# A change to a kernel

A Trainium2 kernel in Tile. Each change is traced through the code before it is run; then its result is given, and at the end why.

## The inputs

From the reference program:

~~~python
D_MODEL = 1024
BATCH = 1
SEQ = 1024
DEPTH = 1
D_MIX = D_MODEL
GDN_HEADS = 4
GDN_HEAD_DIM = 128
GDN_WIDTH = GDN_HEADS * GDN_HEAD_DIM
POOL_WINDOWS = (2, 4, 8, 16)
POOL_GROUPS = len(POOL_WINDOWS)
POOL_WIDTH = D_MIX - GDN_WIDTH
POOL_GROUP_DIM = POOL_WIDTH // POOL_GROUPS
CONV_K = 4
CHUNK = 64
D_FF = ((8 * D_MODEL // 3 + 255) // 256) * 256
D_IN = 4 * GDN_WIDTH + 2 * GDN_HEADS + POOL_WIDTH
N_MOD = 9
EPS = 1e-6
kernel_name = "hybrid_gdn_pool_macaron_adaln"
_drawn_inputs = setup_inputs
def setup_inputs(seed: int = 0) -> dict:
    key = jax.random.key(seed)
    ks = jax.random.split(key, 24)
    f32 = jnp.float32
    L, D = DEPTH, D_MODEL
    def nrm(k, shape, scale):
        return jax.random.normal(k, shape, f32) * scale
    def gain(k, shape):
        return 1.0 + 0.02 * jax.random.normal(k, shape, f32)
    dt = jnp.exp(jax.random.uniform(ks[11], (L, GDN_HEADS), f32, np.log(1e-3), np.log(1e-1)))
    return {
        "x": nrm(ks[0], (BATCH, SEQ, D), 1.0),
        "c": nrm(ks[1], (BATCH, D), 1.0),
        "w_ada": nrm(ks[2], (L, D, N_MOD * D), 0.5 * D ** -0.5),
        "b_ada": nrm(ks[3], (L, N_MOD * D), 0.01),
        "norm_ffn1": gain(ks[4], (L, D)),
        "ffn1_gate": nrm(ks[5], (L, D, D_FF), D ** -0.5),
        "ffn1_up": nrm(ks[6], (L, D, D_FF), D ** -0.5),
        "ffn1_down": nrm(ks[7], (L, D_FF, D), D_FF ** -0.5),
        "norm_mix": gain(ks[8], (L, D)),
        "w_in": nrm(ks[9], (L, D, D_IN), D ** -0.5),
        "conv_w": nrm(ks[10], (L, CONV_K, 3 * GDN_WIDTH), CONV_K ** -0.5),
        "a_log": jnp.log(jax.random.uniform(ks[12], (L, GDN_HEADS), f32, 1.0, 16.0)),
        "dt_bias": dt + jnp.log(-jnp.expm1(-dt)),
        "gdn_norm": gain(ks[13], (L, GDN_HEAD_DIM)),
        "pool_w": nrm(ks[14], (L, POOL_GROUPS, POOL_GROUP_DIM, POOL_GROUP_DIM), POOL_GROUP_DIM ** -0.5),
        "pool_scale": gain(ks[15], (L, POOL_WIDTH)),
        "w_out": nrm(ks[16], (L, D_MIX, D), D_MIX ** -0.5),
        "norm_ffn2": gain(ks[17], (L, D)),
        "ffn2_gate": nrm(ks[18], (L, D, D_FF), D ** -0.5),
        "ffn2_up": nrm(ks[19], (L, D, D_FF), D ** -0.5),
        "ffn2_down": nrm(ks[20], (L, D_FF, D), D_FF ** -0.5),
        "final_norm": gain(ks[21], (D,)),
    }
def setup_inputs(seed=0):
    import zlib
    import numpy as np
    out = dict(_drawn_inputs(seed))
    spreads = {}
    factors = {'b_ada': 5.518,
     'norm_ffn1': 8.0,
     'norm_mix': 8.0,
     'a_log': 2.745,
     'gdn_norm': 38.744,
     'pool_scale': 28.714,
     'norm_ffn2': 40.699,
     'final_norm': 7.84}
    for name, (base, spread) in spreads.items():
        noise = np.random.default_rng([zlib.crc32(name.encode()), seed]).standard_normal(out[name].shape)
        drawn = base * np.exp(spread * noise) if base else spread * noise
        out[name] = __import__('jax').numpy.asarray(drawn.astype(out[name].dtype))
    for name, factor in factors.items():
        out[name] = (out[name] * factor).astype(out[name].dtype)
    return out
~~~

## The kernel

This version passes the check below. Parts that the changes do not touch are left out, as marked.

~~~python
from contextlib import ExitStack
import concourse.bass as bass
import concourse.tile as tile
from concourse import mybir
from concourse._compat import with_exitstack
from concourse.masks import make_identity
F32 = mybir.dt.float32
F32R = mybir.dt.float32r
AF = mybir.ActivationFunctionType
ALU = mybir.AluOpType
AX = mybir.AxisListType
P = 128
D = 1024
T = 1024
HT = 512
KT = D // P
DFF = 2816
NH = 4
NBH = 4
EPS = 1e-6
NPAIR = DFF // (2 * P)
NS = NPAIR - 1
SLOTS = ("p1", "p2", "p5", "p6", "p3", "p7", "q4")
WINDOWS = (2, 4, 8, 16)
class Order:
    HOP = 0.2
    SAME = 0.13
    TABLE = 1.3
    def __init__(self, **free):
        self.left = dict(free)
        self.flags, self.tasks, self.events = set(), [], []
        self.busy = {"PE": 0.0, "V": 0.0, "S": 0.0, "G": 0.0, "D": 0.0}
        self.table, self.seq, self.t = None, 0, 0.0
    def spawn(self, gen, rank):
        self.seq += 1
        self.tasks.append({"gen": gen, "rank": rank, "seq": self.seq, "ready": self.t, "ask": None, "last": None, "end": self.t})
        return self.tasks[-1]
    def put(self, what, n=1):
        self.events.append((self.t, "put", what, n))
    def set(self, key):
        self.events.append((self.t, "set", key, 0))
# ... lines 42 to 57 left out
        elif what in self.busy:
            task["ready"] = max(end, task["end"] + (self.HOP if what != task["last"] else 0.0 if what == "PE" else self.SAME))
    def run(self):
# ... lines 61 to 63 left out
        while self.tasks:
# ... lines 65 to 71 left out
            for task in self.tasks:
# ... lines 73 to 77 left out
                elif a[0] == "flag":
                    if a[1] not in self.flags:
                        continue
                    key = (task["ready"], task["rank"], task["seq"], task)
                elif a[0] == "wait":
                    key = (task["ready"], task["rank"], task["seq"], task)
                else:
# ... lines 85 to 100 left out
            if a[0] == "need":
                self.left[a[1]] -= a[2]
                self.step(task, at, at)
            elif a[0] in ("flag", "wait"):
                self.step(task, at, at)
            else:
# ... lines 107 to 119 left out
):
# ... lines 121 to 123 left out
        def __init__(self, engine, key):
            self.engine, self.key = engine, key
        def __getattr__(self, name):
            f = getattr(self.engine, name)
            def g(*args, **kwargs):
                ins = f(*args, **kwargs)
                return tc.keep_in_program_order(ins) if self.key in pinned else ins
            return g
    V, S, G, PE = Pin(nc.vector, "V"), Pin(nc.scalar, "S"), Pin(nc.gpsimd, "G"), Pin(nc.tensor, "PE")
    uid = [0]
    def nm(s):
        uid[0] += 1
        return f"{s}_{uid[0]}"
    const = ctx.enter_context(tc.tile_pool(name="const", bufs=1))
    apool = ctx.enter_context(tc.tile_pool(name="apool", bufs=1))
    hpool = ctx.enter_context(tc.tile_pool(name="hpool", bufs=1))
    gpool = ctx.enter_context(tc.tile_pool(name="gpool", bufs=1))
    rawp = ctx.enter_context(tc.tile_pool(name="rawp", bufs=4))
    splitp = ctx.enter_context(tc.tile_pool(name="splitp", bufs=6))
    work = ctx.enter_context(tc.tile_pool(name="work", bufs=2))
    small = ctx.enter_context(tc.tile_pool(name="small", bufs=4))
    psum = ctx.enter_context(tc.tile_pool(name="psum", bufs=2, space=bass.MemoryType.PSUM))
    dram = ctx.enter_context(tc.tile_pool(name="dram", bufs=1, space=bass.MemoryType.DRAM))
    def bank(tag="mm"):
        bufs = {"mm": 2, "aux": 3, "rec": 1, "po": 2}[tag]
        return psum.tile([P, HT], F32, tag=tag, bufs=bufs, name=nm(tag))
    def pm():
        return work.tile([P, HT], F32, tag="pm", bufs=4, name=nm("pm"))
    def cvt(n=HT):
        return work.tile([P, n], F32, tag="cv", bufs=4, padded_shape=[P, 528], name=nm("cv"))
    def gtile(i, dt=F32):
        return gpool.tile([P, HT], dt, tag=f"G{i}", name=nm(f"G{i}"))
    def atile(i, dt=F32):
        return apool.tile([P, HT], dt, tag=f"A{i}", name=nm(f"A{i}"))
    def htile(k, h):
        return hpool.tile([P, 2, HT], F32R, tag=f"H{k}_{h}", name=nm(f"H{k}_{h}"))
    def cst(shape, name):
        return const.tile(shape, F32, tag=name, name=name)
# ... lines 162 to 165 left out
    mgt = const.tile([P, P], F32R, tag="mgt", name="mgt")
# ... lines 167 to 169 left out
    LEVELS = [16, 32, 64]
# ... lines 171 to 189 left out
    def blk(t, n):
        return t[:, n * P : (n + 1) * P]
    xs = {}
    xv = x.rearrange("a (n p) d -> p (a n) d", p=P)
    A = {}
    def load_x(h):
        if h == 0:
            for n in range(4):
                t = hpool.tile([P, D], F32, tag=f"H{n}_1", name=nm("x"))
                nc.sync.dma_start(out=t, in_=xv[:, n])
                xs[h, n] = (t[:, 0:HT], t[:, HT:D])
        else:
            for n in range(4):
                xs[h, n] = (gtile(8 + 2 * n), gtile(9 + 2 * n))
            for b in range(2):
                for n in range(4):
                    nc.sync.dma_start(out=xs[h, n][b], in_=xv[:, 4 + n, b * HT : (b + 1) * HT])
# ... lines 207 to 220 left out
    def square_x(h, ss, bs, ns=range(4)):
        for b in bs:
            for n in ns:
                S.activation(cvt(), xs[h, n][b], AF.Square, accum_out=ss[:, b, n : n + 1])
    def rms_x(ss):
        rx = small.tile([P, 4], F32, tag="rx", bufs=2, name=nm("rx"))
        V.tensor_tensor(rx, ss[:, 0], ss[:, 1], op=ALU.add)
        V.tensor_scalar(rx, rx, 1.0 / D, EPS, op0=ALU.mult, op1=ALU.add)
        G.tensor_tensor(rx, rx, neghalf[:, 0:4], op=ALU.pow)
        diag = cvt()
        G.tensor_tensor(diag.rearrange("p (n j) -> p n j", n=4), ident.unsqueeze(1).broadcast_to([P, 4, P]), rx.unsqueeze(2).broadcast_to([P, 4, P]), op=ALU.mult)
        return diag
    def spread_x(diag):
        ps = bank("aux")
        PE.matmul(ps, lhsT=ones, rhs=diag, start=True, stop=True)
        R = work.tile([P, HT], F32, tag="U", bufs=4, name=nm("R"))
        S.copy(R, ps)
        return R
    def transpose_x(h, ds, tags):
        todo = []
        banks = {d: bank(t) for d, t in zip(ds, tags)}
        for n in range(4):
            for d in ds:
                PE.transpose(banks[d][:, n * P : (n + 1) * P], xs[h, n][d // 4][:, (d % 4) * P : (d % 4 + 1) * P], ident)
        for d in ds:
            A[d, h] = atile(d + 8 * h)
            todo.append((A[d, h], banks[d]))
        return todo
# ... lines 249 to 251 left out
    class Quarter:
        def __init__(self, q):
            self.q, self.tiles, self.acc = q, [], None
            for k in range(KT):
                if q == 0:
                    t = apool.tile([P, 2, 256], F32, tag=f"A{8 + k}", name=nm("adah"))
                elif k % 2 == 0:
                    pair = hpool.tile([P, 2, 2, 256], F32, tag=f"H{4 + k // 2}_{q % 2}", name=nm("adah"))
                    t = pair[:, 0]
                else:
                    t = pair[:, 1]
                nc.sync.dma_start(out=t, in_=w_ada.rearrange("a (k p) (j m) -> p (a k) j m", p=P, m=D)[:, k, 0:2, q * 256 : (q + 1) * 256])
                self.tiles.append(t)
        def multiply(self, E, ks):
            for k in ks:
# ... lines 267 to 269 left out
                elif E is V:
                    self.acc = work.tile([P, 2, 256], F32, tag="U", bufs=4, name=nm("ada"))
# ... lines 272 to 276 left out
                else:
                    self.acc = work.tile([P, 2, 256], F32, tag="U", bufs=4, name=nm("ada"))
                    S.mul(self.acc, raw, col)
        def transposed(self):
            ps = bank("rec")
            for b in range(4):
                PE.transpose(blk(ps, b), self.block(self.acc, b), ident)
            self.reduce(ps)
            self.finish()
        def block(self, t, b):
            return t[:, b // 2, (b % 2) * P : (b % 2 + 1) * P]
        def on_tensor(self, ps, dcs, ks=range(KT)):
            for k in ks:
                for b in range(4):
                    PE.matmul(blk(ps, b), lhsT=self.block(self.tiles[k], b), rhs=blk(dcs[k // 4], k % 4), start=False, stop=(k == KT - 1), skip_group_check=True)
        def add_acc(self, ps):
            for b in range(4):
                PE.matmul(blk(ps, b), lhsT=self.block(self.acc, b), rhs=ident, start=False, stop=True, skip_group_check=True)
        def reduce(self, ps):
            self.red = small.tile([P, 4], F32, tag="red", name=nm("red"))
            V.tensor_reduce(self.red, ps.rearrange("p (m k) -> p m k", k=P), axis=AX.X, op=ALU.add)
        def finish(self):
            q = self.q
            sl = slice(q * 2, q * 2 + 2)
            for j in (1, 0):
                V.tensor_tensor(mod[j][:, sl], self.red[:, 2 * j : 2 * j + 2], cols[:, j * 8 + q * 2 : j * 8 + q * 2 + 2], op=ALU.add)
            V.scalar_tensor_tensor(acol[0][:, sl], mod[1][:, sl], 1.0, cols[:, 72 + q * 2 : 74 + q * 2], op0=ALU.add, op1=ALU.mult)
    fg = [cst([P, 8], f"fg{i}") for i in range(2)]
    def make_acol(i, ch):
        sl = slice(ch * 4, ch * 4 + 4)
        V.scalar_tensor_tensor(acol[i][:, sl], mod[3 * i + 1][:, sl], 1.0, cols[:, 72 + 8 * i + ch * 4 : 76 + 8 * i + ch * 4], op0=ALU.add, op1=ALU.mult)
    def unit_load(src):
        raw = rawp.tile([P, 4, P], F32, tag="raw", name=nm("raw"))
        nc.sync.dma_start(out=raw[:, : src.shape[1]], in_=src)
        return raw
    def unit_high(raw, n=4):
        ws = splitp.tile([P, 2, 4, P], F32R, tag="split", name=nm("split"))
        S.copy(ws[:, 0, :n], raw[:, :n])
        return ws
    def unit_low(raw, ws, n=4):
        V.tensor_tensor(ws[:, 1, :n], raw[:, :n], ws[:, 0, :n].bitcast(F32), op=ALU.subtract)
    def wunit(src):
        n = src.shape[1]
        raw = unit_load(src)
        ws = unit_high(raw, n)
        unit_low(raw, ws, n)
        return ws
    def wsrc(w, j, off=0):
        v = w.rearrange("a (k p) f -> p (a k) f", p=P)
        return [v[:, 4 * u : 4 * u + 4, off + j * P : off + (j + 1) * P] for u in range(2)]
    def first_units(cols3):
        return [lambda w=w, j=j, u=u: wunit(w.rearrange("a (k p) f -> p (a k) f", p=P)[:, 4 * u : 4 * u + 4, j * P : (j + 1) * P]) for u in range(2) for w, j in cols3]
    def wcol(w, j, off=0):
        return [wunit(src) for src in wsrc(w, j, off)]
    def mm3(ps, ws, j, mv, first, last):
        PE.matmul(ps, lhsT=ws[:, 0, j], rhs=mv[0], start=first, stop=False)
        PE.matmul(ps, lhsT=ws[:, 0, j], rhs=mv[1], start=False, stop=False)
        PE.matmul(ps, lhsT=ws[:, 1, j], rhs=mv[0], start=False, stop=last)
    def three(ps, ws, j, mv, first, last):
        for e, (a, b) in enumerate(((0, 0), (0, 1), (1, 0))):
            yield ("PE", 0.2153)
            PE.matmul(ps, lhsT=ws[:, a, j], rhs=mv[b], start=first and e == 0, stop=last and e == 2)
    def hi_lo(dst, src):
        S.copy(dst[0], src)
        V.tensor_tensor(dst[1], src, dst[0].bitcast(F32), op=ALU.subtract)
    H, XN = {}, {}
    def ad():
        return work.tile([P, HT], F32, tag="ad", bufs=6, name=nm("ad"))
    def ztile(dt=F32):
        return work.tile([P, HT], dt, tag="zs", bufs=4, name=nm("zs"))
    def utile(dt=F32):
        return work.tile([P, HT], dt, tag="U", bufs=4, name=nm("U"))
    def xtile(k, h):
        if k >= KT // 2:
            return gtile(8 + 2 * (k - KT // 2) + h)
        return pm() if h else ad()
    def column_sums(parts, ps):
        for n in range(parts[0].shape[1] // P):
            for e, t in enumerate(parts):
                PE.matmul(ps[:, n : n + 1], lhsT=t[:, n * P : (n + 1) * P], rhs=ones[:, 0:1], start=(e == 0), stop=(e == len(parts) - 1))
    def column_rms(parts, tag="aux"):
        ps = bank(tag)
        column_sums(parts, ps)
        n = parts[0].shape[1] // P
        r = small.tile([P, 4], F32, tag="rx", bufs=2, name=nm("rx"))[:, :n]
        V.tensor_scalar(r, ps[:, :n], 1.0 / D, EPS, op0=ALU.mult, op1=ALU.add)
        G.tensor_tensor(r, r, neghalf[:, :n], op=ALU.pow)
        return r
    def row_diag(r):
        diag = cvt()
        V.tensor_tensor(diag.rearrange("p (n j) -> p n j", n=4), ident.unsqueeze(1).broadcast_to([P, 4, P]), r.unsqueeze(2).broadcast_to([P, 4, P]), op=ALU.mult)
        return diag
    def modulate_steps(h, R, i, src, ks=range(KT), lag=2):
        pend = []
        def low():
            xn, b, ht = pend.pop(0)
            V.scalar_tensor_tensor(ht[:, 1], xn, b, ht[:, 0].bitcast(F32), op0=ALU.add, op1=ALU.subtract)
        def step(k):
            r = R() if callable(R) else R
            xn = XN[k, h] = xtile(k, h)
            a, b = acol[i][:, k : k + 1], mod[3 * i][:, k : k + 1]
            V.scalar_tensor_tensor(xn, src[k, h], a, r, op0=ALU.mult, op1=ALU.mult)
            ht = htile(k, h)
            H[k, h] = ht
            S.activation(ht[:, 0], xn, AF.Identity, bias=b)
            pend.append((xn, b, ht))
            while pend and (len(pend) > lag or k == ks[-1]):
                low()
        return [lambda k=k: step(k) for k in ks]
    def modulate(*args):
        for f in modulate_steps(*args):
            f()
    def sq_add(parts, src, upto=KT):
        i = len(parts)
        sq = work.tile([P, HT], F32, tag="U", bufs=4, name=nm("acc")) if i == 0 else cvt()
        sq = sq[:, : src.shape[1]]
        S.activation(sq, src, AF.Square)
        parts.append(sq)
        if 0 < i < upto:
            G.tensor_tensor(parts[0], parts[0], sq, op=ALU.add)
    def proj(ps, units, h):
        for k in range(KT):
            mm3(ps, units[k // 4], k % 4, (H[k, h][:, 0], H[k, h][:, 1]), k == 0, k == KT - 1)
    def make_fg(i, j):
        V.tensor_scalar(fg[i], mod[j], 0.5, None, op0=ALU.mult)
    def full(t):
        return t.rearrange("(n x) -> n x", x=16512)[:, 0:16384].rearrange("n (p c) -> p n c", c=P)
    def diag_blocks(t):
        return t.rearrange("(m y) -> m y", y=2064)[:, 0:2048].rearrange("m (r c) -> m r c", c=P)[:, :, 0:16]
    first = ((0, 0, ffn1_gate), (0, 1, ffn1_up), (1, 0, ffn1_gate), (1, 1, ffn1_up))
    def w0_loads(u):
        return {(f, m): unit_load(w.rearrange("a (k p) f -> p (a k) f", p=P)[:, 4 * u : 4 * u + 4, f * P : (f + 1) * P]) for f, m, w in first}
    def w0_high(raws, js=range(4)):
        return {first[j][:2]: unit_high(raws[first[j][:2]]) for j in js}
    def w0_low(raws, ws, js=None):
        for k in ws if js is None else [first[j][:2] for j in js]:
            unit_low(raws[k], ws[k])
    def first_mm(h, ks, js=range(4)):
        order = ((0, 0), (0, 1), (1, 0))
        for k in ks:
            for e, (a, b) in enumerate(order):
                for f, m, _ in [first[j] for j in js]:
                    if (f, m, h) in pss:
                        PE.matmul(pss[f, m, h], lhsT=w0[f, m][:, a, k % 4], rhs=H[k, h][:, b], start=k == e == 0, stop=k == KT - 1 and e == 2)
# ... lines 421 to 431 left out
    ss = [small.tile([P, 2, 4], F32, tag="xss", bufs=2, name=nm("xss")) for h in range(2)]
# ... lines 433 to 467 left out
    def x1(ds, engines):
        for (t, ps), e in zip(transpose_x(1, ds, ("aux",) * 3), engines):
            (V.tensor_copy if e is V else S.copy)(t, ps)
# ... lines 471 to 483 left out
    for f, m in ((0, 0), (0, 1), (1, 0)):
        pss[f, m, 1] = bank("aux")
    for k, step in enumerate(modulate_steps(1, R1, 0, A, range(0, 4), 1)):
        step()
        if k < 3:
# ... lines 489 to 514 left out
    for h in range(2):
        for d in range(KT):
            xpark[d, h] = dram.tile([P, HT], F32, tag=f"xpark{d}_{h}", name=nm("xpark"))
# ... lines 518 to 525 left out
    XD = {}
    zt = cvt()
    V.memset(zt, 0.0)
    for par in range(2):
        for h in range(2):
            XD[par, h] = dram.tile([4 * 16512], F32, tag=f"xd{par}{h}", name=f"xd{par}{h}")
# ... lines 532 to 535 left out
    wbs = const.tile([P, KT, 16], F32R, tag="wbs", name="wbs")
# ... lines 537 to 542 left out
    gparts = [const.tile([P, NH, 8], F32R, tag=f"gg{e}", name=f"gg{e}") for e in range(2)]
# ... lines 544 to 547 left out
    b4 = [P, NBH, P]
    order = Order(mm=0, aux=0, rec=1, po=0, cv=4, pm=0, U=4, zs=4, raw=4, split=4, tmp=16, ad=2, lane=2)
    spawn, put, mark = order.spawn, order.put, order.set
    def need(what, n=1):
        return ("need", what, n)
    def flag(*key):
        return ("flag", key)
    def v4(t):
        return t.rearrange("p (n j) -> p n j", n=NBH)
    def bc_cols(cl):
        return cl.unsqueeze(2).broadcast_to(b4)
    def bc_mask(m):
        return m.unsqueeze(1).broadcast_to(b4)
    def sm(shape, tag, bufs=3):
        return work.tile(shape, F32, tag=tag, bufs=bufs, name=nm(tag))
    def gset(hd, i, h):
        j = 2 * i + h
        if hd % 2 == 0:
            return atile(12 + j) if j < 4 else gtile(j - 4)
        return gtile(4 + j)
    free = list(range(16))
    def temp(dt=F32):
        i = free.pop(0)
        return i, atile(i, dt)
    def release(i):
        free.append(i)
        put("tmp")
    def arrive(key, us=2.5):
        yield ("wait", us)
        mark(key)
    def ada_load(j, ch, k, cell):
        yield ("D", 0.5)
        cell.append(ad())
        nc.sync.dma_start(out=cell[0], in_=wav[:, k, j * D + ch * 512 : j * D + ch * 512 + 512])
        yield ("wait", 2.5)
        mark(("ad", j, ch, k))
    def ada_loads(seq, cells):
        for j, ch in seq:
            yield need("ad")
            cells[j, ch] = ad()
            for k in range(KT):
                yield need("ad")
                cells[j, ch, k] = []
                spawn(ada_load(j, ch, k, cells[j, ch, k]), 4)
    def ada_tasks():
# ... lines 593 to 595 left out
        for j, ch in seq:
            for k in range(KT):
                yield flag("ad", j, ch, k)
                raw, acc = cells[j, ch, k][0], cells[j, ch]
                yield ("V", 0.66 if k else 0.4)
                if k == 0:
                    V.tensor_scalar(acc, raw, cs[:, 0:1], None, op0=ALU.mult)
                else:
                    V.scalar_tensor_tensor(acc, raw, cs[:, k : k + 1], acc, op0=ALU.mult, op1=ALU.add)
                put("ad")
            yield need("aux")
            yield ("PE", 0.43)
            ps = bank("aux")
            for i in range(4):
                PE.transpose(blk(ps, i), blk(acc, i), ident)
            put("ad")
            yield ("V", 0.8)
            red = small.tile([P, 4], F32, tag="red", name=nm("red"))
# ... lines 614 to 626 left out
    def late_task():
        yield flag("W", 0, 9, "p1")
        yield ("D", 2.0)
        nc.sync.dma_start(out=wba, in_=w_in.rearrange("a (k p) f -> p (a k) f", p=P)[:, :, 2048:2056])
# ... lines 631 to 641 left out
    combos, ring, made, gdram, wsplit, wraw, sums, refs = {}, {}, {}, {}, {}, {}, {}, {}
    plans = []
    for st in range(2):
        wg, wu, wd = gates[st]
        todo = []
        for j in range(1, NPAIR):
            for m, w in enumerate((wg, wu)):
                todo.append({"kind": "gu"[m], "j": j, "nk": 4, "w": w, "up": m})
        at = [0] * 4
        for t in range(2 * NS):
            d = t % 4
            hi = min(NS, t + 1, at[d] + 4)
            if at[d] < hi:
                todo.append({"kind": "d", "d": d, "lo": at[d], "nk": hi - at[d], "w": wd})
                at[d] = hi
        plans.append(todo)
    NP1 = 2 * (NPAIR - 1)
    last_use = {p: max(n for n, e in enumerate(plans[0]) if e["kind"] == "d" and e["lo"] <= p < e["lo"] + e["nk"]) for p in range(NS)}
    def wblock(e, i, j):
        if e["kind"] == "d":
            v = e["w"].rearrange("a (f p) d -> p (a f) d", p=P)
            return v[:, 2 * e["lo"] + j : 2 * (e["lo"] + e["nk"]) : 2, (2 * e["d"] + i) * P : (2 * e["d"] + i + 1) * P]
        v = e["w"].rearrange("a (k p) f -> p (a k) f", p=P)
        return v[:, 4 * j : 4 * j + 4, (2 * e["j"] + i) * P : (2 * e["j"] + i + 1) * P]
    slots = [(0, v) for v in SLOTS[:6]]
    for n in range(1, len(plans[0])):
        slots += [(n, "p1"), (n - 1, "q4")] + [(n, v) for v in SLOTS[1:6]]
    slots.append((len(plans[0]) - 1, "q4"))
    def drop(st, n, b):
        refs[st, n, b] -= 1
        if refs[st, n, b] == 0:
            put("cv" if n % 2 else "raw")
    def seven_raws(st):
        for n, e in enumerate(plans[st]):
            tag = "cv" if n % 2 else "raw"
            for b in ("11", "21", "22", "12"):
                yield need(tag)
                yield ("D", 0.5)
                raw = cvt() if n % 2 else rawp.tile([P, HT], F32, tag="raw", name=nm("raw"))
                raw = raw.rearrange("p (k f) -> p k f", f=P)[:, : e["nk"]]
                nc.sync.dma_start(out=raw, in_=wblock(e, int(b[0]) - 1, int(b[1]) - 1))
                wraw[st, n, b] = raw
                refs[st, n, b] = {"11": 3, "12": 2, "21": 2, "22": 2}[b]
                spawn(arrive(("raw", st, n, b)), 3)
    def seven_splits(st):
        for n, v in slots:
            yield need("split")
            spawn(split_weights(st, n, v), 3)
    def split_weights(st, n, v):
        nk = plans[st][n]["nk"]
        tt, cp = 0.08 + 0.13 * nk, 0.1 + 0.105 * nk
        plain = {"p1": "11", "p2": "12", "q4": "22"}
        def wr(b):
            return wraw[st, n, b]
        def sm4():
            return pm().rearrange("p (k f) -> p k f", f=P)[:, :nk]
        if v in plain:
            yield flag("raw", st, n, plain[v])
            src = wr(plain[v])
        else:
            a, b, op = {"p5": ("21", "22", ALU.add), "p6": ("p5", "11", ALU.subtract), "p3": ("12", "p6", ALU.subtract), "p7": ("11", "21", ALU.subtract)}[v]
            for x in (a, b):
                yield flag("sum" if x[0] == "p" else "raw", st, n, x)
            yield need("pm")
            yield ("V", tt)
            src = sm4()
            V.tensor_tensor(src, *(sums[st, n, x] if x[0] == "p" else wr(x) for x in (a, b)), op=op)
            sums[st, n, v] = src
            refs[st, n, v] = 2 if v in ("p5", "p6") else 1
            for x in (a, b):
                if x[0] == "p":
# ... lines 713 to 717 left out
        ws = splitp.tile([P, 2, 4, P], F32R, tag="split", name=nm("split"))
# ... lines 719 to 727 left out
    def dropsum(st, n, v):
        refs[st, n, v] -= 1
        if refs[st, n, v] == 0:
            put("pm")
    def seven(st):
        banks = {}
        for n, v in slots:
            e = plans[st][n]
            if v in ("p1", "p2", "p5"):
                tag = "mm" if v == "p1" else "po"
                yield need(tag)
                banks[n, v] = bank(tag)
            elif v != "p3":
                yield flag("read", st, n, {"p6": "p1", "p7": "p6", "q4": "p7"}[v])
            else:
                yield flag("read", st, n, "p5")
            ps = banks[n, {"p2": "p2", "p5": "p5", "p3": "p5"}.get(v, "p1")]
            yield flag("W", st, n, v)
            ws = wsplit[st, n, v]
            for k in range(e["nk"]):
# ... lines 748 to 750 left out
                else:
                    if v in ("p5", "p6", "p7", "q4"):
                        yield flag("B", st, v, k)
                        mv = combos[st, v, k]
                    else:
                        ht = H[k + (0 if v == "p1" else 4), 1 if v == "p3" else 0]
                        mv = ht[:, 0], ht[:, 1]
                for i, (a, b) in enumerate(((0, 0), (0, 1), (1, 0))):
                    yield ("PE", 0.2267)
                    PE.matmul(ps, lhsT=ws[:, a, k], rhs=mv[b], start=k == i == 0 and v in ("p1", "p2", "p5"), stop=k == e["nk"] - 1 and i == 2, skip_group_check=True)
            put("split")
            if n == NP1 - 1:
                mark(("vfree", st, v))
            if e["kind"] == "d":
                for p in range(e["lo"], e["lo"] + e["nk"]):
                    if last_use[p] == n:
                        mark(("gfree", st, p, v))
                        if v == "p5" and p + 4 >= NS:
                            put("U")
                            put("zs")
            spawn({"g": gate_read, "u": up_read, "d": down_read}[e["kind"]](st, n, v, ps, banks), 0.8)
    def gate_read(st, n, v, ps, banks):
        j = plans[st][n]["j"]
        key = {"p2": (0, 0), "p3": (0, 1), "q4": (1, 0), "p7": (1, 1)}
        if v in ("p1", "p5", "p6"):
            yield need("tmp")
            yield ("S", 0.52)
            sums[st, n, v] = temp()
            S.copy(sums[st, n, v][1], ps)
            mark(("read", st, n, v))
            return
        if v == "q4":
            yield need("tmp")
            yield ("S", 0.52, "Silu")
# ... lines 785 to 787 left out
        else:
            other = {"p2": "p1", "p3": "p6", "p7": "p5"}[v]
            yield flag("read", st, n, other)
            i, t = sums[st, n, other]
            yield ("V", 0.6)
            V.tensor_tensor(t, t, ps, op=ALU.add)
            if v == "p7":
                mark(("read", st, n, v))
            else:
                put("po")
# ... lines 798 to 801 left out
    def up_read(st, n, v, ps, banks):
        j = plans[st][n]["j"]
        key = {"p2": (0, 0), "p3": (0, 1), "q4": (1, 0), "p7": (1, 1)}
        if v in ("p1", "p5", "p6"):
            yield need("tmp")
            yield ("S", 0.52)
            sums[st, n, v] = temp()
            S.copy(sums[st, n, v][1], ps)
            mark(("read", st, n, v))
            return
        if v == "q4":
            yield flag("silu", st, j, key[v])
            i, t = made["s", st, j, key[v]]
# ... lines 815 to 817 left out
        else:
            other = {"p2": "p1", "p3": "p6", "p7": "p5"}[v]
            yield flag("read", st, n, other)
            i, t = sums[st, n, other]
            yield ("V", 0.6)
            V.tensor_tensor(t, t, ps, op=ALU.add)
            if v == "p7":
                mark(("read", st, n, v))
            else:
                put("po")
# ... lines 828 to 834 left out
    def down_read(st, n, v, ps, banks):
        d = 2 * plans[st][n]["d"]
        todo = {"p1": (0, 0), "p2": (0, 0), "p5": (1, 1), "p6": (0, 1), "p3": (0, 1), "p7": (1, 1), "q4": (1, 0)}[v]
        a = d + todo[0], todo[1]
        yield flag("mod", 8 if st else 2)
# ... lines 840 to 842 left out
        if v in ("p2", "p3"):
            put("po")
        elif v == "q4":
            put("mm")
        else:
            mark(("read", st, n, v))
        if n == len(plans[st]) - 1 or d // 2 not in [e["d"] for e in plans[st][n + 1 :]]:
            mark(("summed", st, a, v))
    def silu_task(st, j, f, h, ps, tag):
        yield need("tmp")
        yield ("S", 0.52, "Silu")
        made["s", st, j, (f, h)] = temp()
        S.activation(made["s", st, j, (f, h)][1], ps, AF.Silu)
        put(tag)
        mark(("silu", st, j, (f, h)))
    def glu_task(st, j, f, h, ps, tag):
        yield flag("silu", st, j, (f, h))
        yield ("V", 0.6)
        i, t = made["g", st, j, (f, h)] = made["s", st, j, (f, h)]
        V.tensor_tensor(t, t, ps, op=ALU.mult)
        put(tag)
        mark(("glu", st, j, (f, h)))
    def first_tag(f, m, h):
        return "aux" if h else ("po" if f else "mm")
    def first_rest():
        yield need("mm")
        ps = bank()
        for k in range(KT):
            yield from three(ps, (up1, w0[1, 1])[k // 4], k % 4, (H[k, 1][:, 0], H[k, 1][:, 1]), k == 0, k == KT - 1)
            if k < 4:
                mark(("b12", 0, k))
            if k % 4 == 3:
                put("split")
        spawn(glu_task(0, 0, 1, 1, ps, "mm"), 0.8)
    def combine_task(st):
        shift = mod[6 * st]
        if st:
            for k in range(KT):
                for h in range(2):
                    yield flag("H", 2, k, h)
        yield ("V", 0.1)
        db = cst([P, 4], f"db{st}")
        V.tensor_tensor(db, shift[:, 4:8], shift[:, 0:4], op=ALU.subtract)
        for k in range(KT // 2):
            xa, xb, xc, xd = XN[k, 0], XN[k, 1], XN[k + 4, 0], XN[k + 4, 1]
            b = shift[:, k + 4 : k + 5]
            for i in range(4):
                yield ("V", 0.62)
                if i == 0:
                    V.tensor_tensor(xa, xb, xa, op=ALU.subtract)
                elif i == 1:
                    V.scalar_tensor_tensor(xb, xd, db[:, k : k + 1], xb, op0=ALU.add, op1=ALU.subtract)
                elif i == 2:
                    V.scalar_tensor_tensor(xd, xd, b, xa, op0=ALU.add, op1=ALU.subtract)
                else:
                    V.scalar_tensor_tensor(xc, xc, b, xd, op0=ALU.add, op1=ALU.subtract)
            for v, src in (("p5", xa), ("p6", xd), ("q4", xc), ("p7", xb)):
                spawn(combo_split(st, k, v, src), 1.6)
    def combo_split(st, k, v, src):
        if v == "p5":
            yield need("U")
            yield need("zs")
        elif v == "q4":
            yield flag("b12", st, k)
        elif v == "p7":
            for x in ("p6", "q4"):
                yield flag("B", st, x, k)
        yield ("S", 0.52)
        if v == "p5":
            mv = utile(F32R), ztile(F32R)
        elif v == "p6":
            mv = gtile(2 * k, F32R), gtile(2 * k + 1, F32R)
        elif v == "q4":
            ht = htile(k, 1)
            mv = ht[:, 0], ht[:, 1]
        else:
            mv = gtile(8 + 2 * k, F32R), gtile(9 + 2 * k, F32R)
        S.copy(mv[0], src)
        yield ("V", 0.6)
        V.tensor_tensor(mv[1], src, mv[0].bitcast(F32), op=ALU.subtract)
        if v in ("p5", "p7"):
            put("ad" if v == "p5" else "pm")
        combos[st, v, k] = mv
        mark(("B", st, v, k))
    def parts_task(st, j):
        key = [(f, h) for f in range(2) for h in range(2)]
        for x in key:
            yield flag("glu", st, j, x)
        g = {x: made["g", st, j, x] for x in key}
        if j == NS:
            todo = [(x, g[x]) for x in key]
        else:
            t = []
            for i in range(4):
                if i != 2:
                    yield need("tmp")
                yield ("G", 1.25)
                t.append(g[0, 1] if i == 2 else temp())
                a, b = ((g[0, 1], g[0, 0]), (g[1, 1], t[0]), (g[1, 1], g[0, 1]), (g[1, 0], t[1 if i == 3 else 0]))[i]
                G.tensor_tensor(t[i][1], a[1], b[1], op=ALU.subtract)
            todo = [("p1", g[0, 0]), ("p2", g[1, 0]), ("p5", t[0]), ("p6", t[1]), ("p3", g[1, 1]), ("p7", t[2]), ("q4", t[3])]
        for v, src in todo:
            yield need("lane")
            yield need("tmp")
            spawn(part_task(st, j, v, *src, *temp(F32R)), 3.5)
            if v == (1, 1):
                mark(("cut", st))
    def part_task(st, j, v, i, src, ihi, hi):
# ... lines 951 to 954 left out
        V.tensor_tensor(lo, src, hi.bitcast(F32), op=ALU.subtract)
        to = gdram[st, j, v] = dram.tile([P, 2, HT], F32, tag=f"g{j}_{v}", name=nm("gd"))
        for e, t in enumerate((hi, lo)):
            yield ("D", 0.5)
            nc.sync.dma_start(out=to[:, e], in_=t.bitcast(F32))
# ... lines 960 to 964 left out
    def ring_task(st):
        for p in range(NPAIR):
            r = p % 4
            for v in SLOTS if p < NS else ((0, 0), (0, 1), (1, 0), (1, 1)):
                place = v if p < NS else {(0, 0): "p1", (1, 0): "p2", (1, 1): "p3", (0, 1): "q4"}[v]
                if p < 4:
                    yield flag("vfree", st, place)
                else:
                    yield flag("gfree", st, p - 4, place)
                yield flag("gd", st, p, v)
                yield ("D", 0.5)
                src = gdram[st, p, v]
                if place in ("p5", "p6", "p7"):
                    mv = (utile(F32R), ztile(F32R)) if place == "p5" else tuple(gtile((0 if place == "p6" else 8) + 2 * r + e, F32R) for e in range(2))
                    nc.sync.dma_start(out=mv[0].bitcast(F32), in_=src[:, 0])
                    yield ("D", 0.5)
                    nc.sync.dma_start(out=mv[1].bitcast(F32), in_=src[:, 1])
                else:
                    ht = htile(r + (4 if place in ("p2", "p3") else 0), 1 if place in ("p3", "q4") else 0)
                    nc.sync.dma_start(out=ht.bitcast(F32), in_=src)
                    mv = ht[:, 0], ht[:, 1]
                key = (st, p, v) if p < NS else (st, p, *v)
                ring[key] = mv
                spawn(arrive(("G", *key), 3.0), 3)
    def rest_task(st):
        yield flag("read", st, NP1 - 1, "p1")
        for t in range(4):
            for d in (2 * t, 2 * t + 1):
                for h in range(2):
                    while d + 8 * h not in free or (("cut", st) not in order.flags and len(free) < 4):
                        yield ("wait", 0.5)
                    free.remove(d + 8 * h)
                    order.left["tmp"] -= 1
                    yield ("D", 0.5)
                    A[d, h] = atile(d + 8 * h)
                    nc.sync.dma_start(out=A[d, h], in_=rest[st][d, h])
                    spawn(arrive(("rest", st, (d, h))), 3)
    def last_src(wd, dp):
        return wd.rearrange("a (f p) d -> p (a f) d", p=P)[:, 2 * NS : 2 * NS + 2, 2 * dp * P : (2 * dp + 2) * P]
    def load2(src):
        raw = rawp.tile([P, 2, 2 * P], F32, tag="raw", name=nm("raw"))
        nc.sync.dma_start(out=raw, in_=src)
        return raw
    def wunit2(src):
        raw = load2(src)
        ws = splitp.tile([P, 2, 2, 2 * P], F32R, tag="split", name=nm("split"))
        S.copy(ws[:, 0], raw)
        V.tensor_tensor(ws[:, 1], raw, ws[:, 0].bitcast(F32), op=ALU.subtract)
        return ws
    last_parts = ([], [])
    def last_pair():
        for h in range(2):
            for d in range(KT):
# ... lines 1018 to 1021 left out
                for f in range(2):
                    yield flag("G", 0, NS, f, h)
                    for e, (a, b) in enumerate(((0, 0), (0, 1), (1, 0))):
                        yield ("PE", 0.2267)
                        PE.matmul(ps, lhsT=u[:, a, f, (d % 2) * P : (d % 2 + 1) * P], rhs=ring[0, NS, f, h][b], start=f == e == 0, stop=f == 1 and e == 2)
# ... lines 1027 to 1030 left out
    def last_read(ps, d, h):
        for v in {(0, 0): ("p2",), (0, 1): ("p3",), (1, 0): ("q4",), (1, 1): ("p7",)}[d % 2, h]:
            yield flag("summed", 0, (d, h), v)
        yield ("V", 0.66)
        V.scalar_tensor_tensor(A[d, h], ps, fg[0][:, d : d + 1], A[d, h], op0=ALU.mult, op1=ALU.add)
        put("mm")
        spawn(square_task(1, h, d, last_parts[h], A[d, h]), 2)
        yield ("D", 0.5)
        park[d, h] = dram.tile([P, HT], F32, tag=f"park{d}_{h}", name=nm("park"))
        nc.sync.dma_start(out=park[d, h], in_=A[d, h])
    unit = {}
    def unit_raw(key, src, load):
        yield ("D", 0.5)
        unit["raw", key] = load(src)
        yield ("wait", 2.5)
        mark(("uraw", key))
    def unit_split(key):
        yield flag("uraw", key)
        raw = unit["raw", key]
        yield ("S", 0.52)
        ws = splitp.tile([P, 2, *raw.shape[1:]], F32R, tag="split", name=nm("split"))
        S.copy(ws[:, 0], raw)
        yield ("V", 0.6)
        V.tensor_tensor(ws[:, 1], raw, ws[:, 0].bitcast(F32), op=ALU.subtract)
        put("raw")
        unit[key] = ws
        mark(("unit", *key) if isinstance(key, tuple) else ("unit", key))
    def raws_task(units):
        yield from seven_raws(0)
        for dp in range(4):
            yield need("raw")
            spawn(unit_raw(("last", dp), last_src(ffn1_down, dp), load2), 3)
        for i, src in enumerate(units):
            yield need("raw")
            spawn(unit_raw(i, src, unit_load), 3)
        yield from seven_raws(1)
    def splits_task(units):
        yield from seven_splits(0)
        for key in [("last", dp) for dp in range(4)] + list(range(len(units))):
            yield need("split")
            spawn(unit_split(key), 3)
        yield from seven_splits(1)
    def low_task(k, h, i, xn):
        yield ("S", 0.61)
        ht = htile(k, h)
        H[k, h] = ht
        b = mod[3 * i][:, k : k + 1]
        S.activation(ht[:, 0], xn, AF.Identity, bias=b)
        yield ("V", 0.66)
        V.scalar_tensor_tensor(ht[:, 1], xn, b, ht[:, 0].bitcast(F32), op0=ALU.add, op1=ALU.subtract)
        if i == 1:
            put("pm")
        mark(("H", i, k, h))
    def square_task(st, h, i, parts, src):
        yield need("cv" if i else "U")
        yield ("S", 0.52)
        sq = cvt() if i else work.tile([P, HT], F32, tag="U", bufs=4, name=nm("acc"))
        S.activation(sq, src, AF.Square)
        parts.append(sq)
        if i:
            yield flag("sum", st, h, i - 1)
            yield ("G", 1.6)
            G.tensor_tensor(parts[0], parts[0], sq, op=ALU.add)
            put("cv")
        mark(("sum", st, h, i))
    def norm_task(h, i, parts, src, rank):
# ... lines 1097 to 1104 left out
        r = small.tile([P, 4], F32, tag="rx", bufs=2, name=nm("rx"))
# ... lines 1106 to 1113 left out
        R = bank("aux")
        PE.matmul(R, lhsT=ones, rhs=diag, start=True, stop=True)
        put("cv")
        for k in range(KT):
            if i == 1:
                yield need("pm")
            elif k < KT // 2:
                yield need("pm" if h else "ad")
            elif h == 0:
                yield flag("mix", 3, 1)
            yield ("V", 0.66)
            xn = pm() if i == 1 else xtile(k, h)
            XN[k, h] = xn
            V.scalar_tensor_tensor(xn, src[k, h], acol[i][:, k : k + 1], R, op0=ALU.mult, op1=ALU.mult)
            if i == 2:
# ... lines 1129 to 1131 left out
    def ba_task(ps, h):
        yield ("S", 0.48)
        bas[h] = gtile(14 + h)
        S.copy(bas[h][0:16], ps[0:16])
        put("rec")
        mark(("ba", h))
    def gates_task():
        for h in range(2):
            yield flag("ba", h)
        yield need("aux")
        yield need("pm")
        yield ("PE", 0.4)
        ps = bank("aux")
        for n in range(8):
            PE.transpose(ps[:, n * 16 : n * 16 + 16], bas[n // 4][0:16, (n % 4) * P : (n % 4 + 1) * P], ident[0:16, 0:16])
        gt = pm()
        off = [192]
        sb = gt[:, 0:128].rearrange("p (n j) -> p n j", j=16)
# ... lines 1150 to 1156 left out
        def t32():
            off[0] += 32
            return gt[:, off[0] - 32 : off[0]].rearrange("p (h n) -> p h n", n=8)
# ... lines 1160 to 1163 left out
        ax = t32()
        V.scalar_tensor_tensor(ax, xx, -1.0, xx, op0=ALU.mult, op1=ALU.max)
        nea = gt[:, 400:404]
        yield ("S", 0.22, "Exp")
# ... lines 1168 to 1179 left out
        V.scalar_tensor_tensor(pl, pl, 2.0, s1, op0=ALU.add, op1=ALU.mult)
        V.tensor_scalar(xx, xx, 0.0, None, op0=ALU.max)
        V.tensor_tensor(xx, xx, pl, op=ALU.add)
        V.tensor_scalar(nea, nea, -1.0, None, op0=ALU.mult)
# ... lines 1184 to 1202 left out
    def decay_task(hd, h):
# ... lines 1204 to 1207 left out
        for e in range(2):
            yield ("G", 1.0)
            rhs.append(work.tile([P, HT], F32R, tag="pm", bufs=4, name=nm("pm")))
# ... lines 1211 to 1225 left out
    def pre_task(hd, h):
        st = gst[hd][h]
# ... lines 1228 to 1299 left out
        U = sm([P, HT], "U", 4)
# ... lines 1301 to 1303 left out
        st["ud"] = dram.tile([4 * 16512], F32, tag=f"ud{h}", bufs=2, name=nm("ud"))
# ... lines 1305 to 1317 left out
        st.update(q=q, k=k, ktok=ktok, vp=vp, pt=pt, U=U, nw=nw, nwe=nwe, rq=rq, rq2=rq2)
# ... lines 1319 to 1324 left out
        ub, xb, tb = (t[0:64, o : o + 256].rearrange("p (r c) -> p r c", c=16) for t, o in ((Xs[0], 0), (Xs[0], 256), (Xs[1], 0)))
# ... lines 1326 to 1348 left out
    def level_task(hd, h):
        yield flag("base", hd, h)
        yield flag("pre", hd, h)
        U, X = gst[hd][h]["U"], gst[hd][h]["X"]
        yield need("pm")
        for i in range(4, 7):
            if i < 6:
                yield ("V", 0.6)
                XT = pm() if i == 4 else XT
# ... lines 1358 to 1386 left out
    def late_v2(ps, st, n, cell):
        yield ("S", 0.25)
        v2 = sm([P, P], "v2", 2)
        S.mul(v2, blk(ps, 1), st["nw"][:, n : n + 1])
        cell.append(v2)
        yield ("PE", 0.21)
        PE.matmul(blk(cell[0], n), lhsT=blk(st["pt"], n), rhs=v2, start=True, stop=True)
        mark(("po2", id(st), n))
    def rec_task():
        for hd in range(NH):
            for h in range(2):
# ... lines 1398 to 1405 left out
                for n in range(4):
# ... lines 1407 to 1414 left out
                    R = sm([P, P], "Rr", 2)
# ... lines 1416 to 1431 left out
        st = gst[hd][h]
# ... lines 1433 to 1471 left out
        cv = cvt(528)
# ... lines 1473 to 1480 left out
    def conv_rest(cv, ct, hd, w, h):
        yield ("V", 0.4)
        acc = cvt()
        V.tensor_scalar(acc, cv[:, 16:528], ccols[:, 36 + ct : 37 + ct], None, op0=ALU.mult)
        for j in range(3):
            yield ("V", 0.66)
            V.scalar_tensor_tensor(acc, cv[:, 13 + j : 525 + j], ccols[:, j * 12 + ct : j * 12 + ct + 1], acc, op0=ALU.mult, op1=ALU.add)
        yield ("S", 0.52, "Silu")
        qk[hd, w, h] = atile(4 * (hd % 3) + 2 * w + h) if w < 2 else gtile(12 + h)
        S.activation(qk[hd, w, h], acc, AF.Silu)
        put("cv", 2)
        mark(("t", hd, w, h))
    def z_task(ps, hd, h):
        yield need("zs")
        yield ("S", 0.48, "Silu")
        zs[hd, h] = work.tile([P, HT], F32, tag="zs", bufs=4, name=nm("zs"))
        S.activation(zs[hd, h], ps, AF.Silu)
        put("mm")
        mark(("z", hd, h))
    def pool_task(ps, g, h):
        yield need("cv", 3)
        yield ("S", 0.65)
        p = cvt(528)
        if h == 0:
            V.memset(p[:, 0:16], 0.0)
            S.copy(pcarry[:, g], ps[:, 496:512])
        else:
            S.copy(p[:, 0:16], pcarry[:, g])
        S.copy(p[:, 16:528], ps)
        put("mm")
        spawn(pool_rest(p, g, h), 2)
# ... lines 1512 to 1537 left out
    def split_task(h):
        yield flag("projections", h)
        for k in OUT_ORDER:
            yield flag("mix", k, h)
            yield ("S", 0.52)
            t = htile(k, h)
            S.copy(t[:, 0], mix[k, h])
            spawn(split_low(k, h, t), 2 + h)
    def split_low(k, h, t):
        yield ("V", 0.6)
        V.tensor_tensor(t[:, 1], mix[k, h], t[:, 0].bitcast(F32), op=ALU.subtract)
        mixs[k, h] = (t[:, 0], t[:, 1])
        mark(("split", k, h))
    def out_task(ps, d, h):
        yield flag("mod", 5)
        yield ("V", 0.66)
        V.scalar_tensor_tensor(A[d, h], ps, mod[5][:, d : d + 1], A[d, h], op0=ALU.mult, op1=ALU.add)
        put("mm")
        spawn(square_task(2, h, d, out_parts[h], A[d, h]), 2)
        yield ("D", 0.5)
        rest[1][d, h] = dram.tile([P, HT], F32, tag=f"rest{d}_{h}", name=nm("rest"))
        nc.sync.dma_start(out=rest[1][d, h], in_=A[d, h])
    out_parts = ([], [])
    def tile_plan():
        def heads(hd):
            return [("qkv", hd, w, wsrc(w_in, 4 * w + hd)) for w in range(3)]
        def z(hd):
            return [("z", hd, 0, wsrc(w_in, 12 + hd))]
        pools = [("pool", g, 0, wsrc(w_in, 16 + g, 8)) for g in (3, 2, 1, 0)]
        return heads(1)[:2] + z(0) + heads(1)[2:] + heads(2) + z(1) + heads(3) + z(2) + z(3) + pools
    plan = tile_plan()
    OUT_ORDER = (7, 6, 5, 0, 1, 2, 4, 3)
    OUT_TILES = ((0, 1, 2, 3, 14, 15, 12, 13), (4, 5, 6, 7, 10, 11, 8, 9))
    OUT_AFTER = {14: 6, 12: 5, 4: 1, 6: 2, 10: 4, 8: 3}
    BANKS = (("po", "po", "mm"), ("mm", "aux", "aux"))
    def together(us, i, h, pq):
        for t in BANKS[h]:
            yield need(t)
        pq[:] = [bank(t) for t in BANKS[h]]
        for k in range(KT):
            yield flag("H", i, k, h)
            for e in range(3):
                yield flag("unit", us(3 * (k // 4) + e))
                u = unit[us(3 * (k // 4) + e)]
                yield from three(pq[e], u, k % 4, (H[k, h][:, 0], H[k, h][:, 1]), k == 0, k == KT - 1)
            if h == 1 and k % 4 == 3:
                put("split", 3)
# ... lines 1585 to 1675 left out
    for st in range(2):
# ... lines 1677 to 1700 left out
    def mid2(piece, d, parts):
# ... lines 1702 to 1706 left out
        st = fin[piece]
# ... lines 1708 to 1712 left out
        def turn():
            for n in range((hi - lo) // P):
                if i % 4 == 0:
                    st["ps"][n] = bank(("po", "po", "aux", "aux")[n + lo // P])
                PE.transpose(blk(st["ps"][n], d % 4), blk(y, n), ident)
                if i == 3:
                    st["sb"][n] = work.tile([P, HT], F32, tag="zs", bufs=4, name=nm("fin"))
                    S.copy(st["sb"][n], st["ps"][n])
# ... lines 1721 to 1725 left out
        st = fin[piece]
        def sums():
            st["r"] = column_rms((parts[0], parts[-1]), "rec")
        def rows_out(n):
            r = st["r"][:, n : n + 1]
            for e, b in enumerate(st["order"]):
                src = st["ps"][n] if e else st["sb"][n]
                o = pm() if e else src
                if (n + e) % 2:
                    V.tensor_scalar(o, src, r, None, op0=ALU.mult)
                else:
                    S.mul(o, src, r)
                nc.sync.dma_start(out=outv[:, 4 * h + lo // P + n, b * HT : (b + 1) * HT], in_=o)
# ... lines 1739 to 1760 left out
_INS = ['x', 'c', 'w_ada', 'b_ada', 'norm_ffn1', 'ffn1_gate', 'ffn1_up', 'ffn1_down', 'norm_mix', 'w_in', 'conv_w',
        'a_log', 'dt_bias', 'gdn_norm', 'pool_w', 'pool_scale', 'w_out', 'norm_ffn2', 'ffn2_gate', 'ffn2_up',
        'ffn2_down', 'final_norm']
def kernel(**inputs):
# ... lines 1765 to 1769 left out
    for name in _INS:
        a = _np.ascontiguousarray(inputs[name])
        arrays[f"in_{name}"] = a
        args.append(nc.dram_tensor(f"in_{name}", a.shape, mybir.dt.from_np(a.dtype), kind="ExternalInput").ap())
    args.append(nc.dram_tensor("out_0", (1, T, D), F32, kind="ExternalOutput").ap())
# ... lines 1775 to 1779 left out
~~~

## The check

Each version is built for the chip and then run in the instruction-level simulator with its race detector on. The run must end, and the outputs must be finite and agree with the reference within bounds. A version can fail by a data race, a semaphore race, a deadlock, NaN or inf, wrong values, a read of memory that it has not written, or a refusal by the build. The simulator fills memory that was never written with NaN and refuses most reads of bytes that still belong to an earlier tile. Tile gives a tile its slot at its first write; tiles of one tag take their slots in the order in which the code first writes them, while other ready work may be reordered; a deadlock over slots is found when the kernel is built.

## Change 1, to the kernel above

~~~diff
--- before.py
+++ after.py
@@ -567,7 +567,8 @@
         return gtile(4 + j)
     free = list(range(16))
     def temp(dt=F32):
-        i = free.pop(0)
+        i = max(free, key=lambda i: (i % 8, i))
+        free.remove(i)
         return i, atile(i, dt)
     def release(i):
         free.append(i)
@@ -663,8 +664,9 @@
             return v[:, 2 * e["lo"] + j : 2 * (e["lo"] + e["nk"]) : 2, (2 * e["d"] + i) * P : (2 * e["d"] + i + 1) * P]
         v = e["w"].rearrange("a (k p) f -> p (a k) f", p=P)
         return v[:, 4 * j : 4 * j + 4, (2 * e["j"] + i) * P : (2 * e["j"] + i + 1) * P]
-    slots = [(0, v) for v in SLOTS[:6]]
-    for n in range(1, len(plans[0])):
+    slots = [(n + m, v) for n in range(0, NP1, 2) for v in SLOTS for m in range(2)]
+    slots += [(NP1, v) for v in SLOTS[:6]]
+    for n in range(NP1 + 1, len(plans[0])):
         slots += [(n, "p1"), (n - 1, "q4")] + [(n, v) for v in SLOTS[1:6]]
     slots.append((len(plans[0]) - 1, "q4"))
     def drop(st, n, b):
@@ -883,10 +885,10 @@
         yield ("V", 0.1)
         db = cst([P, 4], f"db{st}")
         V.tensor_tensor(db, shift[:, 4:8], shift[:, 0:4], op=ALU.subtract)
-        for k in range(KT // 2):
-            xa, xb, xc, xd = XN[k, 0], XN[k, 1], XN[k + 4, 0], XN[k + 4, 1]
-            b = shift[:, k + 4 : k + 5]
-            for i in range(4):
+        for i, v in enumerate(("p5", "p7", "p6", "q4")):
+            for k in range(KT // 2):
+                xa, xb, xc, xd = XN[k, 0], XN[k, 1], XN[k + 4, 0], XN[k + 4, 1]
+                b = shift[:, k + 4 : k + 5]
                 yield ("V", 0.62)
                 if i == 0:
                     V.tensor_tensor(xa, xb, xa, op=ALU.subtract)
@@ -896,8 +898,7 @@
                     V.scalar_tensor_tensor(xd, xd, b, xa, op0=ALU.add, op1=ALU.subtract)
                 else:
                     V.scalar_tensor_tensor(xc, xc, b, xd, op0=ALU.add, op1=ALU.subtract)
-            for v, src in (("p5", xa), ("p6", xd), ("q4", xc), ("p7", xb)):
-                spawn(combo_split(st, k, v, src), 1.6)
+                spawn(combo_split(st, k, v, (xa, xb, xd, xc)[i]), 1.4)
     def combo_split(st, k, v, src):
         if v == "p5":
             yield need("U")
@@ -987,7 +988,7 @@
                 ring[key] = mv
                 spawn(arrive(("G", *key), 3.0), 3)
     def rest_task(st):
-        yield flag("read", st, NP1 - 1, "p1")
+        yield flag("vfree", st, "p7")
         for t in range(4):
             for d in (2 * t, 2 * t + 1):
                 for h in range(2):
~~~

### Trace

**1. The diff, hunk by hunk.**
- `temp` picks the free index largest by `(i % 8, i)` instead of the oldest. It touches tags A0 to A15 and count `tmp`.
- `slots` interleaves entries n and n+1 for n below NP1, then returns to the old down pattern. It touches tags split, raw, cv, pm, and banks mm and po.
- `combine_task` now loops i outside and k inside, with names `("p5","p7","p6","q4")`.
- `combo_split` is spawned after each single operation, at rank 1.4. It touches XN in ad, pm, G8 to G15, and counts `ad` and `pm`.
- `rest_task` starts on `vfree p7` instead of `read p1`. It touches the A tiles.

**2. `temp`.** The first picks are 15, 7, 14, 6. `free.remove(i)` removes exactly the chosen index, and `release` appends it again. `rest_task` wants d = 0, 1 first, and these are now the last to be lent. Every index is still guarded by `d + 8 * h not in free`. An empty list would raise on `max`, just as `pop(0)` did, and `need("tmp")` counts 16. This closes.

**3. Slots coverage.** NPAIR = 11 and NS = 10, so NP1 = 20. First trip: (0,p1),(1,p1),(0,p2),(1,p2),…,(0,q4),(1,q4). Middle trip, n = 10: the same with 10 and 11. Last, n = 18: it ends (18,q4),(19,q4). Then (20,p1..p7), followed by (21,p1),(20,q4) and so on. Every (n,v) appears once, and q4 of 19 is not repeated.

**4. Do the banks suffice?** For pair 0 and 1, p1 takes mm twice and p2 takes po twice. (0,p5) then needs a po, which `put("po")` in the p2 read gives after `read p1`. (0,p6) returns to the p1 bank after `read p1`, p3 to the p5 bank after `read p5`, and q4 to the p1 bank after `read p7`. `start` is set only for p1, p2 and p5, each in its own bank. The Trainium skill page on PSUM says `first_mm` clears bits only in its own bank, so entry 1 does not disturb entry 0.

**5. Can `seven` take both mm before `first_rest`?** That would close a ring: weight sum p5 needs pm, pm needs combo p7, that needs q4, that needs `b12`, and `b12` comes from `first_rest`. If `seven` ran beside `first_rest`, (0,p1) would take one mm, but then sit on `flag("W", 0, 0, "p1")` until a raw load arrives (0.5 + 2.5 or more). In the planner the silu and glu reads return mm earlier than that, so `first_rest` should get the other. The lines that start the two are left out, so the order is likely rather than proved. (1,p1) then waits for the glu of `first_rest`.

**6. pm for the weight sums.** Sums p5(0), p5(1), p6(0), p6(1) use at most four. p5(n) is released once p6(n) is computed and its own split is done. p3 and p7 release after their own split. At most one held sum per entry waits for another pm, so two of four, and the ring does not close. The raw references 3, 2, 2, 2 match p1/p6/p7, p2/p3, p5/p7 and p5/q4. Entry n uses raw and n+1 uses cv, four each.

**7. `combine_task` values.** i=0 writes xa = xb − xa, i=1 xb from xd and old xb, i=2 xd from xd and xa, i=3 xc from xc and new xd. For one k the order is unchanged. The sources `(xa, xb, xd, xc)[i]` agree with p5, p7, p6, q4. The values are the same.

**8. Do the early splits overwrite anything?** p7 writes `gtile(8 + 2 * k)` and `gtile(9 + 2 * k)`, where `xtile` puts xc and xd. `for x in ("p6", "q4"): yield flag("B", st, x, k)` holds it until both are split. This closes for G. xb has no reader after i=1 except its own split, so `put("pm")` is sound.

**9. Is `put("ad")` still after the last use of xa?** `xtile` gives `ad()` for h=0, k<4, so xa is an ad tile. Formerly p5 was spawned after all four operations of its k. Now it is spawned after i=0, and `put("ad" if v == "p5" else "pm")` follows its two operations. But i=2 still reads xa: `V.scalar_tensor_tensor(xd, xd, b, xa, ...)`. For k=0 that is the ninth combine operation, about 0.75 per step: near 7 in the planner's time, later with splits between. The p5 split of k=0 can end near 2.4. So the count says free while the tile is live.

**10. What takes that false credit?** There are six ad slots: four hold XN[0..3,0], and `ad=2` is left. `ada_loads` does `yield need("ad")` for the accumulator, then one per raw. The accumulator has no slot yet, because its first write is `V.tensor_scalar(acc, raw, ...)`. The code order becomes: R0 by DMA, R1 by DMA on the first false credit, R2, R3, R4 on the next three, and then acc. R0 and R1 fill the last two physical slots. R2 to R4 come before acc in first-write order, so acc needs all four xa tiles released, that is, i=2 for k=3.

**11. Does anything force acc before i=2?** R0 arrives about 3 after its issue, so its Vector operation is emitted around 3 to 7. i=2, k=3 is the twelfth combine operation, about 9 or later. The wrappers call `keep_in_program_order` where "V" is in `pinned`. If it is, the acc operation stands ahead of i=2 on Vector. It waits for a slot that only i=2 can release, and i=2 waits behind it. R0 cannot help, since its release needs this same operation. R1's consumer reads acc. The cycle closes and is seen when the kernel is built. The contents of `pinned`, the head of `ada_tasks` and the ranks are left out; if ada starts later or V is not pinned, the false credits only delay DMAs. Tile still keeps a live tile's slot, so no overwrite or race results.

**12. `rest_task`.** `vfree p7` is marked at n = 19 and follows `read p1` of 19, so it is a later start. Down reads begin with (20,p1), after it. The free-list guards remain. This closes.

**13. Weighing.** Slots, weight sums, values and G tiles close. The one premise broken on the printed lines is the early ad credit against the i=2 read. Its natural outcome is a slot cycle at build on an in-order Vector queue, likely but resting on unseen pinning and start times. The mm ring of step 5 has the same kind of outcome and is less likely. The forecast is a deadlock, with a pass as the main alternative.

Verdict before the run: it deadlocks (chance of passing: 38 in 100).

### Result

The version deadlocked.

~~~text
DeadlockException: Deadlock detected!
Tile raw_277_1191 (needed by I-1192, InstDMACopy from kernel.py::684) is waiting for a slot of tag 'raw' of pool 'rawp' (bufs=4); all of that tag's slots are held by raw_199_914, raw_202_921, raw_203_923, raw_206_931.
Tile cv_303_1300 (needed by I-1301, InstDMACopy from kernel.py::684) is waiting for a slot of tag 'cv' of pool 'work' (bufs=4); all of that tag's slots are held by cv_209_941, cv_212_949, cv_215_958, cv_218_968.
Tile ad_224_990 (needed by I-991, InstDMACopy from kernel.py::582) is waiting for a slot of tag 'ad' of pool 'work' (bufs=6); all of that tag's slots are held by ad_100_481, ad_114_521, ad_201_918, ad_220_975, ad_222_982, ad_84_391.
If the tiles on a line above must be live at the same time, raise bufs= for their tag or give some of them another tag.
  line 1776, in kernel: with tile.TileContext(nc) as tc:
~~~

## Trying a fix

Steps 9 to 11 found this fault: ad_224_990, the transfer of I-991 at line 582, waits while all six `ad` slots are held, likely ad_84, ad_100 and ad_114 by `XN` tiles. The credit must follow both the p5 split and the i=2 read of `xa`.

~~~diff
--- before.py
+++ after.py
@@ -897,4 +897,5 @@
                 elif i == 2:
                     V.scalar_tensor_tensor(xd, xd, b, xa, op0=ALU.add, op1=ALU.subtract)
+                    mark(("xa", st, k))
                 else:
                     V.scalar_tensor_tensor(xc, xc, b, xd, op0=ALU.add, op1=ALU.subtract)
@@ -922,8 +923,11 @@
         yield ("V", 0.6)
         V.tensor_tensor(mv[1], src, mv[0].bitcast(F32), op=ALU.subtract)
-        if v in ("p5", "p7"):
-            put("ad" if v == "p5" else "pm")
+        if v == "p7":
+            put("pm")
         combos[st, v, k] = mv
         mark(("B", st, v, k))
+        if v == "p5":
+            yield flag("xa", st, k)
+            put("ad")
     def parts_task(st, j):
         key = [(f, h) for f in range(2) for h in range(2)]
~~~

Each `ad` credit now comes after both readers of its `xa` are emitted, so the loads and the accumulator never outnumber the six slots in code order. The split is still announced at once, so no matmul waits for the new flag. The waiting raw and cv tiles should be consequences of the blocked Vector queue. The remaining risk is that later credits shift the planner's order and expose a ring over banks or temporaries; the printed counts argue against it. Chance of passing: 77 in 100.

The patched version passed the check.

The run confirms that returning the `ad` credit after both the p5 split and the i=2 read of `xa` cures the fault for the check; the patched version was not run on a chip. The roles given to the held tiles were guessed from their numbers, and the blocked Vector queue behind the `raw` and `cv` waits was a guess resting on the left-out `pinned`. The reordered loop and slots stay; what is given up is the earlier place of some ada loads in the code order.

## Why change 1 failed

A planner credit returned after the last reader of its tile is emitted can never lend a slot that a later reader must first free. Returned earlier, it closes a ring where that reader must wait for an operation that itself waits for the slot. This comes from the code's counts and from Tile holding a slot until the tile's last use. Before the change the four combine operations of one k were emitted before any split of that k was spawned, so `put("ad")` in the p5 split always followed the i=2 read.

On a chip. The build stops while the instructions are being ordered, so no program exists and nothing reaches a chip.

The trace in hindsight. Step 9 decided it: the credit precedes the i=2 read. Step 10's order is compatible with the message: the reported waiting tile is needed by an InstDMACopy, and the only DMA into an `ad` tile is the one in `ada_load`, so it is a raw load, and acc, whose first write is a Vector operation, may wait behind it. That acc needs all four xa tiles released is not shown, since the message does not say how many raws come before acc. Step 11's ring through acc is likewise not named; it rested on the left-out `pinned` and ranks. Step 5's mm ring, also resting on left-out lines, is not in the message, and the patched version keeps those slots and passed.

To carry over. When an in-place chain is reordered from per-tile to per-operation and its consumers are spawned earlier, check for each returned slot credit that every later operation still reading that tile has been emitted before the `put`.
